# A change to a kernel

A Trainium2 kernel in Tile for eight cores. Each change is traced through the code before it is run; then its result is given, and at the end why.

## The inputs

From the reference program:

~~~python
D_MODEL = 1024
BATCH = 1
SEQ = 256
DEPTH = 4
N_MIXERS = 3
D_FF = 2816
CONV_WIDTH = 3
POOL_WINDOWS = (2, 4, 8, 16)
POOL_GROUPS = len(POOL_WINDOWS)
POOL_CH = D_MODEL // POOL_GROUPS
HEAD_DIM = 64
N_HEADS = D_MODEL // HEAD_DIM
N_KV_HEADS = 2
GQA_GROUP = N_HEADS // N_KV_HEADS
WINDOW = 128
BLOCK = 128
NUM_BUCKETS = 32
MAX_EXACT = NUM_BUCKETS // 2
MAX_DISTANCE = 128
EPS = 1e-6
N_A = (DEPTH + 2) // 3
N_B = (DEPTH + 1) // 3
N_C = DEPTH // 3
kernel_name = "interleaved_hybrid_conv_pool_swa_macaron"
_drawn_inputs = setup_float32
def setup_float32(seed: int = 0) -> dict:
    key = jax.random.key(0)
    ks = iter(jax.random.split(key, 32))
    def nrm(shape, scale):
        return jax.random.normal(next(ks), shape, jnp.float32) * scale
    def gain(shape):
        return 1.0 + nrm(shape, 0.1)
    qkv_w = (N_HEADS + 2 * N_KV_HEADS) * HEAD_DIM
    return {
        "x": nrm((BATCH, SEQ, D_MODEL), 1.0),
        "ffn1_norm": gain((DEPTH, D_MODEL)),
        "ffn1_w_in": nrm((DEPTH, D_MODEL, 2 * D_FF), D_MODEL ** -0.5),
        "ffn1_w_out": nrm((DEPTH, D_FF, D_MODEL), D_FF ** -0.5),
        "mix_norm": gain((DEPTH, D_MODEL)),
        "ffn2_norm": gain((DEPTH, D_MODEL)),
        "ffn2_w_in": nrm((DEPTH, D_MODEL, 2 * D_FF), D_MODEL ** -0.5),
        "ffn2_w_out": nrm((DEPTH, D_FF, D_MODEL), D_FF ** -0.5),
        "conv_w_in": nrm((N_A, D_MODEL, 3 * D_MODEL), D_MODEL ** -0.5),
        "conv_w": nrm((N_A, CONV_WIDTH, D_MODEL), CONV_WIDTH ** -0.5),
        "conv_w_out": nrm((N_A, D_MODEL, D_MODEL), D_MODEL ** -0.5),
        "pool_w": nrm((N_B, POOL_GROUPS, POOL_CH, POOL_CH), POOL_CH ** -0.5),
        "pool_b": nrm((N_B, D_MODEL), 0.02),
        "pool_scale": 0.5 + nrm((N_B, D_MODEL), 0.05),
        "attn_w_qkv": nrm((N_C, D_MODEL, qkv_w), D_MODEL ** -0.5),
        "attn_b_qkv": nrm((N_C, qkv_w), 0.02),
        "attn_q_norm": gain((N_C, HEAD_DIM)),
        "attn_k_norm": gain((N_C, HEAD_DIM)),
        "attn_sinks": nrm((N_C, N_HEADS), 0.5),
        "attn_w_o": nrm((N_C, N_HEADS * HEAD_DIM, D_MODEL), (N_HEADS * HEAD_DIM) ** -0.5),
        "attn_b_o": nrm((N_C, D_MODEL), 0.02),
        "rel_bias": nrm((NUM_BUCKETS, N_HEADS), 0.5),
    }
def setup_float32(seed=0):
    import zlib
    import numpy as np
    out = dict(_drawn_inputs(seed))
    spreads = {}
    factors = {'pool_b': 5.934,
     'attn_b_qkv': 3.533,
     'attn_q_norm': 3.162,
     'attn_k_norm': 3.825,
     'attn_sinks': 25.051,
     'attn_b_o': 3.751}
    for name, (base, spread) in spreads.items():
        noise = np.random.default_rng([zlib.crc32(name.encode()), seed]).standard_normal(out[name].shape)
        drawn = base * np.exp(spread * noise) if base else spread * noise
        out[name] = __import__('jax').numpy.asarray(drawn.astype(out[name].dtype))
    for name, factor in factors.items():
        out[name] = (out[name] * factor).astype(out[name].dtype)
    return out
def setup_inputs():
    return {k: jnp.asarray(v).astype(jnp.bfloat16) for k, v in setup_float32(0).items()}
~~~

## The kernel

This version passes the check below.

~~~python
import math
import numpy as np
from concourse import bass, mybir
BF = mybir.dt.bfloat16
F32 = mybir.dt.float32
AF = mybir.ActivationFunctionType
ALU = mybir.AluOpType
CORES = ("core_a", "core_b", "hbm")
NT = 128
FS = 352
EPS = 1e-6
NWB = 5
SDT = F32
WINS = (2, 4, 8, 16)
def input_shard_spec():
    return {
        "x": (None, None, CORES),
        "ffn1_w_out": (None, CORES, None),
        "ffn2_w_out": (None, CORES, None),
        "conv_w": (None, None, CORES),
        "conv_w_out": (None, None, CORES),
        "pool_w": (None, ("core_a", "core_b"), None, "hbm"),
        "pool_b": (None, CORES),
        "pool_scale": (None, CORES),
        "attn_sinks": (None, CORES),
        "attn_w_o": (None, None, CORES),
        "attn_b_o": (None, CORES),
        "rel_bias": (None, CORES),
    }
def _buckets(n):
    nf = np.maximum(n, 1).astype(np.float32)
    large = 16 + (np.log(nf / 16) / math.log(128 / 16) * 16).astype(np.int32)
    large = np.minimum(large, 31)
    return np.where(n < 16, n, large).astype(np.int32)
def _tables():
    ident = np.eye(128, dtype=np.float32)
    t = np.arange(128)
    bands = np.zeros((4, 128, 3, 128), np.float32)
    for g, w in enumerate(WINS):
        src, dst = t[:, None], t[None, :]
        own = ((src <= dst) & (src > dst - w)).astype(np.float32)
        prev = (src - 128 > dst - w).astype(np.float32)
        cnt = np.minimum(t + 1, w).astype(np.float32)[None, :]
        bands[g, :, 0] = own / cnt - ident
        bands[g, :, 1] = own / w - ident
        bands[g, :, 2] = prev / w
    d = np.arange(384) - 127
    ok = (d >= 0) & (d < 128)
    onehot = np.zeros((32, 384), np.float32)
    b = _buckets(np.clip(d, 0, 127))
    onehot[b[ok], np.arange(384)[ok]] = 1.0
    maskrow = np.where(ok, 0.0, -1e30).astype(np.float32)
    return ident, bands, onehot, np.stack([maskrow, maskrow])
ORDER = (
    "ABAAAAAABAAAABBABABAAAABBABBwwBBBAwwABBBBwwwwBAAAAAABABAAABBwwwBBAwABBBwwwBBwAABAAAAAAAAABBAAAAA"
    "BABBwBBBwwwBBBBBAABBBwwwwABBAABwwAAAAAAAABBAAAAABABBBBBAwwBABBBBBABBBAwwABBAAwwABwwBAAABAABBAAAA"
    "BAABBAAAAAwwwBABBwwBBBwwwBBBBBAABBBwABBAABwwwAAAwwwwAAAAABBAAAAABABBBBBBBBBBABABBBBBAAABBABwABww"
    "ABwAABAwABABwwwBAABBBAAAwwBAAAwwwAAAAABBAAAAAwwwBABBBBBBBBBBABABBBBBAAAwwwAAAwwwwAAAAABAAAAABwAB"
    "BBBBBBBBBBABBABBBBAAwwwwAAAABABwAAwABBwwBBAABBBBAABBAAAAAAAAABBAAAAABABBBBBBBBBBABABBBBBBB"
)
def kernel(tc, ins, outs):
    nc = tc.nc
    out = outs[0]
    G = [list(range(8))]
    ident_np, bands_np, onehot_np, mask_np = _tables()
    ident_d = nc.inline_tensor(ident_np, name="t_ident")
    bands_d = nc.inline_tensor(bands_np, name="t_bands")
    onehot_d = nc.inline_tensor(onehot_np, name="t_onehot")
    mask_d = nc.inline_tensor(mask_np, name="t_mask")
    from contextlib import ExitStack
    with ExitStack() as st:
        cpool = st.enter_context(tc.sbuf_pool(name="const", bufs=1))
        wpool = st.enter_context(tc.sbuf_pool(name="wts", bufs=1))
        xpool = st.enter_context(tc.sbuf_pool(name="xch", bufs=1))
        apool = st.enter_context(tc.sbuf_pool(name="act", bufs=2))
        psum = st.enter_context(tc.psum_pool(name="ps", bufs=1))
        dpool = st.enter_context(tc.tile_pool(name="dr", bufs=1, space=bass.MemoryType.DRAM))
        pid = nc.sync.partition_id()
        xin = cpool.tile([128, 2, 128], BF, name="xin")
        nc.scalar.dma_start(out=xin[:], in_=ins["x"][0].rearrange("(s p) c -> p s c", p=128))
        ident_f = cpool.tile([128, 128], F32, name="ident_f")
        nc.scalar.dma_start(out=ident_f[:], in_=ident_d[:, :])
        graw = cpool.tile([96, 128], BF, name="graw")
        for j, nm in enumerate(("ffn1_norm", "mix_norm", "ffn2_norm")):
            nc.scalar.dma_start(out=graw[j * 32:j * 32 + 32, :], in_=ins[nm].rearrange("l (k p) -> (l k) p", p=128))
        ident = cpool.tile([128, 128], BF, name="ident")
        nc.vector.tensor_copy(ident[:], ident_f[:])
        half = cpool.tile([128, 128], BF, name="half")
        nc.vector.tensor_scalar(half[:], ident_f[:], 0.5, None, ALU.mult)
        gain = cpool.tile([128, 3, 4, 8], F32, name="gain")
        ones_c = cpool.tile([128, 1], BF, name="ones_c")
        nc.vector.memset(ones_c[:], 1.0)
        negh = cpool.tile([128, 1], F32, name="negh")
        nc.vector.memset(negh[:], -0.5)
        zero = cpool.tile([128, 512], BF, name="zero")
        nc.vector.memset(zero[:], 0.0)
        dummy = cpool.tile([128, 1], F32, name="dummy")
        def preload(f):
            nc.scalar.activation(dummy[:], negh[:], f)
        preload(AF.Silu)
        ones_f = cpool.tile([128, 128], F32, name="ones_f")
        nc.vector.memset(ones_f[:], 1.0)
        ffn_w = {}
        def load_win(i, j, win, kc):
            src = ins["ffn1_w_in" if j == 0 else "ffn2_w_in"]
            for k in range(0, 8, kc):
                for gu in range(2):
                    nc.sync.dma_start(
                        out=win[:, k:k + kc, gu, :],
                        in_=src[i, k * 128:(k + kc) * 128, bass.ds(pid * FS + gu * 2816, FS)]
                        .rearrange("(k p) c -> p k c", p=128))
        def load_wout(i, j, wout, cuts, cs=(0, 1, 2), eng=None):
            so = ins["ffn1_w_out" if j == 0 else "ffn2_w_out"]
            for c in cs:
                kk = 128 if c < 2 else 96
                for lo, hi in zip(cuts[:-1], cuts[1:]):
                    (eng or nc.sync).dma_start(out=wout[:kk, c, lo:hi], in_=so[i, c * 128:c * 128 + kk, lo:hi])
        def ffn_bufs(i, j):
            n = len(ffn_w)
            if n < NWB:
                w = (wpool.tile([128, 8, 2, FS], BF, name=f"win{n}"), wpool.tile([128, 3, 1024], BF, name=f"wout{n}"))
            else:
                w = list(ffn_w.values())[n - NWB]
            ffn_w[i, j] = w
            return w
        def load_ffn(i, j):
            win, wout = ffn_bufs(i, j)
            load_win(i, j, win, 1)
            load_wout(i, j, wout, (0, 352, 704, 1024))
        conv_w = {}
        def load_conv(j):
            wi = wpool.tile([128, 3, 8, 128], BF, name=f"cwi{j}")
            wo = wpool.tile([128, 8, 128], BF, name=f"cwo{j}")
            for b in (1, 2, 0):
                for k in range(0, 8, 2):
                    nc.sync.dma_start(
                        out=wi[:, b, k:k + 2],
                        in_=ins["conv_w_in"][j, k * 128:(k + 2) * 128, bass.ds(pid * 128 + b * 1024, 128)].rearrange("(k p) c -> p k c", p=128))
            for k in range(0, 8, 2):
                nc.sync.dma_start(out=wo[:, k:k + 2], in_=ins["conv_w_out"][j, k * 128:(k + 2) * 128].rearrange("(k p) c -> p k c", p=128))
            conv_w[j] = (wi, wo)
        P, A = {}, {}
        def raw(name, shape, src, eng=None):
            b = cpool.tile(shape, BF, name=name + "_b")
            (eng or nc.sync).dma_start(out=b[:], in_=src)
            return b
        def load_small():
            kof = pid // 4 * 64
            bqkv = ins["attn_b_qkv"]
            ba_b = cpool.tile([128, 256], BF, name="ba_b")
            nc.sync.dma_start(out=ba_b[:, 0:128], in_=bqkv[:, bass.ds(pid * 128, 128)].to_broadcast([128, 128]))
            nc.sync.dma_start(out=ba_b[:, 128:192], in_=bqkv[:, bass.ds(kof + 1024, 64)].to_broadcast([128, 64]))
            nc.sync.dma_start(out=ba_b[:, 192:256], in_=bqkv[:, bass.ds(kof + 1152, 64)].to_broadcast([128, 64]))
            A["ba_b"] = ba_b
            band = cpool.tile([128, 3, 128], F32, name="band")
            nc.sync.dma_start(out=band[:], in_=bands_d[bass.ds(pid // 2, 1)].rearrange("o p k c -> p (o k) c"))
            A["band"] = band
        def load_vectors():
            eng = nc.gpsimd
            A["pb_b"] = raw("pb", [128, 1], ins["pool_b"].rearrange("o p -> p o"), eng)
            yield
            A["ps_b"] = raw("psc", [128, 1], ins["pool_scale"].rearrange("o p -> p o"), eng)
            yield
            A["bo_b"] = raw("abo", [128, 1], ins["attn_b_o"].rearrange("o p -> p o"), eng)
            yield
            A["sink_b"] = raw("sink", [128, 2], ins["attn_sinks"][:, :].to_broadcast([128, 2]), eng)
            yield
            A["rb_b"] = raw("rb", [32, 2], ins["rel_bias"][:, :], eng)
            yield
            gq_b = cpool.tile([128, 2], BF, name="gq_b")
            for h in range(2):
                eng.dma_start(out=gq_b[h * 64:h * 64 + 64, 0:1], in_=ins["attn_q_norm"].rearrange("o p -> p o"))
                yield
                eng.dma_start(out=gq_b[h * 64:h * 64 + 64, 1:2], in_=ins["attn_k_norm"].rearrange("o p -> p o"))
                yield
            A["gq_b"] = gq_b
            oh_f = cpool.tile([32, 384], F32, name="oh_f")
            eng.dma_start(out=oh_f[:], in_=onehot_d[:, :])
            yield
            mk = cpool.tile([2, 384], F32, name="mk")
            eng.dma_start(out=mk[:], in_=mask_d[:, :])
            A["oh_f"], A["mk"] = oh_f, mk
        vec_it = load_vectors()
        def load_pool():
            P["w"] = wpool.tile([128, 2, 128], BF, name="plw")
            nc.sync.dma_start(out=P["w"][:], in_=ins["pool_w"][0, 0].rearrange("(k p) c -> p k c", p=128))
        def load_attn():
            wqkv = ins["attn_w_qkv"]
            kof = pid // 4 * 64
            wa = wpool.tile([128, 8, 256], BF, name="awqkv")
            wo = wpool.tile([128, 8, 128], BF, name="awo")
            for k in range(0, 8, 2):
                ks = slice(k * 128, k * 128 + 256)
                nc.sync.dma_start(out=wa[:, k:k + 2, 0:128], in_=wqkv[0, ks, bass.ds(pid * 128, 128)].rearrange("(k p) c -> p k c", p=128))
                nc.sync.dma_start(out=wa[:, k:k + 2, 128:192], in_=wqkv[0, ks, bass.ds(kof + 1024, 64)].rearrange("(k p) c -> p k c", p=128))
                nc.sync.dma_start(out=wa[:, k:k + 2, 192:256], in_=wqkv[0, ks, bass.ds(kof + 1152, 64)].rearrange("(k p) c -> p k c", p=128))
            for k in range(0, 8, 2):
                nc.sync.dma_start(out=wo[:, k:k + 2], in_=ins["attn_w_o"][0, k * 128:k * 128 + 256].rearrange("(k p) c -> p k c", p=128))
            A.update(wa=wa, wo=wo)
            A["kT"] = cpool.tile([128, 2, 128], SDT, name="kT")
            A["v"] = cpool.tile([128, 2, 64], BF, name="vtok")
        def f32copy(name, b):
            f = cpool.tile(list(b.shape), F32, name=name)
            nc.vector.tensor_copy(f[:], b[:])
            return f
        def load_cw():
            A["cw_b"] = cpool.tile([128, 2, 3], BF, name="cw_b")
            for j in range(2):
                nc.sync.dma_start(out=A["cw_b"][:, j], in_=ins["conv_w"][j].rearrange("w p -> p w"))
        def tap_diags(j):
            if "cwf" not in A:
                A["cwf"] = f32copy("cwf", A["cw_b"])
                A["cw"] = cpool.tile([128, 2, 3, 128], BF, name="cw")
            for k in range(3):
                nc.vector.tensor_scalar(A["cw"][:, j, k], ident_f[:], A["cwf"][:, j, k:k + 1], None, ALU.mult)
        def prep_pool():
            P["b"], P["s"] = f32copy("pbf", A["pb_b"]), f32copy("psf", A["ps_b"])
            P["sb"] = cpool.tile([128, 1], F32, name="psb")
            nc.vector.tensor_tensor(P["sb"][:], P["b"][:], P["s"][:], ALU.mult)
        def prep1():
            A["bo"] = f32copy("abof", A["bo_b"])
            yield
            A["ba"] = f32copy("baf", A["ba_b"])
            yield
            nsink = cpool.tile([128, 2], F32, name="nsink")
            nc.vector.tensor_scalar(nsink[:], A["sink_b"][:], -1.0, None, ALU.mult)
            A["nsink"] = nsink
            A["sb"] = []
            for q in range(2):
                sb = cpool.tile([128, 2, 128 * (q + 1) + 1], F32, name=f"sb{q}")
                nc.vector.tensor_copy(sb[:, :, 128 * (q + 1):], nsink[:].unsqueeze(2))
                A["sb"].append(sb)
            yield
            gq_f = f32copy("gq_f", A["gq_b"])
            gqk = cpool.tile([128, 1], F32, name="gqk")
            nc.vector.scalar_tensor_tensor(gqk[:], gq_f[:, 0:1], -0.125, gq_f[:, 1:2], ALU.mult, ALU.mult)
            A["gqk"] = gqk
            yield
            oh = cpool.tile([32, 384], BF, name="oh")
            nc.vector.tensor_copy(oh[:], A["oh_f"][:])
            yield
            yield
            yield
            tp = psum.tile([2, 384], F32, name="tpt", tag="sm", bufs=2)
            nc.tensor.matmul(tp[:], A["rb_b"][:], oh[:], start=True, stop=True)
            yield
            tb = cpool.tile([2, 384], F32, name="tb")
            nc.vector.scalar_tensor_tensor(tb[:], tp[:], -1.0, A["mk"][:], ALU.mult, ALU.subtract)
            yield
            td = dpool.tile([2, 384], F32, name="td")
            nc.gpsimd.dma_start(out=td[:], in_=tb[:])
            A["td"] = td
        def load_bias():
            brev = cpool.tile([128, 2, 256], F32, name="brev")
            tda = A["td"][:]
            nc.gpsimd.dma_start(out=brev[:], in_=bass.AP(tda.tensor, tda.offset, [[1, 128], [384, 2], [1, 256]]))
            A["brev"] = brev
        def prep2():
            bias = cpool.tile([128, 2, 256], F32, name="bias")
            nc.vector.tensor_copy(bias[:], A["brev"][:, :, ::-1])
            A["bias"] = bias
        ev = [[xpool.tile([128, 8, NT], BF, name=f"ev{s}{b}") for b in range(2)] for s in range(2)]
        rv = [[xpool.tile([128, 8, NT], BF, name=f"rv{s}{b}") for b in range(2)] for s in range(2)]
        fin = [xpool.tile([128, 8, NT], BF, name=f"fin{s}") for s in range(2)]
        shared = [t[:] for l in ev + rv for t in l] + [t[:] for t in fin]
        bufs = {"ev": ev, "rv": rv}
        cnt = {}
        def nxt(kind, s):
            c = cnt.get((kind, s), 0)
            cnt[kind, s] = c + 1
            return bufs[kind][s][c % 2]
        w00 = ffn_bufs(0, 0)
        load_win(0, 0, w00[0], 2)
        load_wout(0, 0, w00[1], (0, 512, 1024))
        load_conv(0)
        load_cw()
        load_ffn(0, 1)
        load_ffn(1, 0)
        load_pool()
        load_small()
        load_ffn(1, 1)
        x = [None, None]
        sqh = [None, None]
        h = [None, None]
        rcol = [None, None]
        uT = [None, None]
        zbuf = {}
        pidv = nc.vector.partition_id()
        with tc.collective(replica_groups=G, shared_outs=shared, sems=80) as cc, \
                tc.manual_schedule(engines={mybir.EngineType.PE, mybir.EngineType.DVE, mybir.EngineType.Activation, mybir.EngineType.Pool}):
            semi = iter(cc.sems)
            def bcast(dst, src, **kw):
                sem = next(semi)
                inc = cc.remote_dma_broadcast_einops(dst, src, remote_sem=sem, **kw)
                cc.wait_inc(sem, inc, acquire=[dst])
            def pow_half(o, i):
                e = negh[:, :1] if o.shape[1] == 1 else negh[:, :1].to_broadcast([128, o.shape[1]])
                nc.gpsimd.tensor_tensor(o, i, e, ALU.pow)
            def gather(s, t):
                dst = nxt("ev", s)
                bcast(dst[:], t, repeat="R p f -> S p R f")
                h[s] = dst
            def newx(s, z, zscale=None):
                xs = apool.tile([128, NT], BF, name="xs", tag="xs", bufs=4)
                xn = apool.tile([128, NT], F32, name="xn", tag=f"xn{s}", bufs=2)
                for o in (xs, xn):
                    if zscale is None:
                        nc.vector.tensor_tensor(o[:], z, x[s][:], ALU.add)
                    else:
                        nc.vector.scalar_tensor_tensor(o[:], z, zscale, x[s][:], ALU.mult, ALU.add)
                    if o is xs:
                        gather(s, xs[:])
                x[s] = xn
            def add_bias(s, b):
                t = apool.tile([128, NT], F32, name="xb", tag=f"xb{s}", bufs=1)
                nc.scalar.activation(t[:], x[s][:], AF.Identity, bias=b)
                x[s] = t
            def squares(s, act_only=False):
                sq = apool.tile([128, 8, NT], BF, name="sqh", tag="sqh")
                nc.scalar.activation(sq[:, 0:4], h[s][:, 0:4], AF.Square)
                if act_only:
                    nc.scalar.activation(sq[:, 4:8], h[s][:, 4:8], AF.Square)
                else:
                    nc.vector.tensor_tensor(sq[:, 4:8], h[s][:, 4:8], h[s][:, 4:8], ALU.mult)
                sqh[s] = sq
            def get_rcol(s):
                mp = psum.tile([128, 1], F32, name="mp", tag="sm", bufs=2)
                for k in range(8):
                    nc.tensor.matmul(mp[:], sqh[s][:, k, :], ones_c[:], start=k == 0, stop=k == 7)
                t = apool.tile([128, 1], F32, name="rm", tag="rm")
                nc.vector.tensor_scalar(t[:], mp[:], 1.0 / 1024.0, EPS, ALU.mult, ALU.add)
                r = apool.tile([128, 1], F32, name="rcol", tag="rcol", bufs=4)
                pow_half(r[:], t[:])
                rcol[s] = r
            def scale_ops():
                for n, (kind, i, j) in enumerate(plan):
                    if kind == "ffn":
                        g, w = gain[:, 2 * j, i], ffn_w[i, j][0]
                        wk = [w[:, k] for k in range(8)]
                    elif kind == "conv":
                        g, w = gain[:, 1, i], conv_w[j][0]
                        wk = [w[:, :, k] for k in range(8)]
                    elif kind == "pool":
                        g = cpool.tile([128, 2], F32, name="pgain")
                        nc.vector.tensor_copy(g[:], gain[:, 1, i, bass.ds(pidv // 2 * 2, 2)])
                        wk = [P["w"][:, k] for k in range(2)]
                    else:
                        g, w = gain[:, 1, i], A["wa"]
                        wk = [w[:, k] for k in range(8)]
                    for k, t in enumerate(wk):
                        if n == 0 and k % 2:
                            nc.scalar.activation(t, t, AF.Copy, scale=g[:, k:k + 1])
                        else:
                            nc.vector.tensor_scalar(t, t, g[:, k:k + 1], None, ALU.mult)
                        yield n
            def ffn(s, i, j, last=False):
                win, wout = ffn_w[i, j]
                gt = apool.tile([128, 3, NT], BF, name="gt", tag="gt")
                gps, gs = [], []
                squares(s, (s, i, j) == (0, 0, 0))
                yield
                def up(c, part):
                    w = 128 if c < 2 else 96
                    if part == 0:
                        gps.append(psum.tile([128, 2, 128], F32, name="gp", tag="gu", bufs=3))
                    for k in range(part * 4, part * 4 + 4):
                        nc.tensor.matmul(gps[c][:, :, :w], h[s][:, k, :], win[:, k, :, c * 128:c * 128 + w], start=k == 0, stop=k == 7)
                def act(c):
                    w = 128 if c < 2 else 96
                    r, gp = rcol[s], gps[c]
                    sg = apool.tile([128, 128], F32, name="sg", tag="sg", bufs=4)
                    nc.scalar.activation(sg[:, :w], gp[:, 0, :w], AF.Silu, scale=r[:])
                    gg = apool.tile([128, 128], BF, name="g", tag="g", bufs=4)
                    nc.vector.scalar_tensor_tensor(gg[:, :w], gp[:, 1, :w], r[:], sg[:, :w], ALU.mult, ALU.mult)
                    gs.append(gg)
                def down(c):
                    kk = 128 if c < 2 else 96
                    for q in range(2):
                        nc.tensor.matmul(yp[q][:], gt[:kk, c, :], wout[:kk, c, q * 512:(q + 1) * 512], start=c == 0, stop=c == 2)
                if (s, i, j) == (0, 0, 0):
                    get_rcol(s)
                    for _ in vec_it:
                        pass
                    warm()
                    scale_to(0)
                    for c in range(3):
                        gps.append(psum.tile([128, 2, 128], F32, name="gp", tag="gu", bufs=3))
                    for k in range(8):
                        for c in range(3):
                            w = 128 if c < 2 else 96
                            nc.tensor.matmul(gps[c][:, :, :w], h[s][:, k, :], win[:, k, :, c * 128:c * 128 + w], start=k == 0, stop=k == 7)
                    act(0)
                    for _ in range(8):
                        yield
                else:
                    up(0, 0)
                    yield
                    up(0, 1)
                    yield
                    get_rcol(s)
                    yield
                    up(1, 0)
                    yield
                    up(1, 1)
                    yield
                    act(0)
                    yield
                    up(2, 0)
                    yield
                    up(2, 1)
                    yield
                act(1)
                act(2)
                yield
                def tr(c, eng):
                    w = 128 if c < 2 else 96
                    tp = psum.tile([128, NT], BF, name="tp", tag="sm" if c == 1 else "tr", bufs=2 if c == 1 else 1)
                    nc.tensor.transpose(tp[:w, :], gs[c][:, :w], ident[:])
                    if eng == "a":
                        nc.scalar.activation(gt[:w, c, :], tp[:w, :], AF.Copy)
                    else:
                        nc.vector.tensor_copy(gt[:w, c, :], tp[:w, :])
                tr(0, "a")
                yield
                tr(1, "v")
                yield
                yp = [psum.tile([128, 512], F32, name=f"yp{q}", tag=f"y{q}", bufs=1) for q in range(2)]
                down(0)
                yield
                tr(2, "a")
                yield
                down(1)
                yield
                down(2)
                yield
                ys = apool.tile([128, 8, NT], BF, name="ys", tag="ys")
                nc.vector.tensor_copy(ys[:, 0:4], yp[0][:].rearrange("p (a b) -> p a b", a=4))
                nc.scalar.activation(ys[:, 4:8], yp[1][:].rearrange("p (a b) -> p a b", a=4), AF.Copy)
                dst = nxt("rv", s)
                bcast(dst[:], ys[:], rearrange="R p S f -> S p R f")
                yield
                zp = psum.tile([128, NT], F32, name="zp", tag="sm", bufs=2)
                if last:
                    nc.tensor.matmul(zp[:], x[s][:], ident_f[:], start=True, stop=False)
                    for k in range(8):
                        nc.tensor.matmul(zp[:], half[:], dst[:, k, :], start=False, stop=k == 7)
                    yield
                    xo = apool.tile([128, NT], BF, name="xo", tag="yb")
                    nc.vector.tensor_copy(xo[:], zp[:])
                    bcast(fin[s][:], xo[:], repeat="R p f -> S p R f")
                    nc.sync.dma_start(out=out[0, s * 128:(s + 1) * 128, :], in_=fin[s][:].rearrange("p r f -> p (r f)"))
                    yield
                    return
                for k in range(8):
                    nc.tensor.matmul(zp[:], dst[:, k, :], half[:], start=k == 0, stop=k == 7)
                yield
                newx(s, zp[:])
                yield
            def proj(s, w):
                zp = psum.tile([128, NT], F32, name="zp", tag="sm", bufs=2)
                for k in range(8):
                    nc.tensor.matmul(zp[:], w[:, k, :], h[s][:, k, :], start=k == 0, stop=k == 7)
                return zp
            def conv(s, j):
                wi, wo = conv_w[j]
                if s == 0:
                    zb = cpool.tile([128, 2 + 2 * NT], BF, name=f"zb{j}")
                    nc.vector.memset(zb[:, 0:2], 0.0)
                    zbuf[j] = zb
                zb = zbuf[j]
                cp = psum.tile([128, 2, NT], F32, name="cp", tag="gu", bufs=3)
                squares(s)
                yield
                def mm(t, b):
                    for k in range(8):
                        nc.tensor.matmul(t, wi[:, b, k, :], h[s][:, k, :], start=k == 0, stop=k == 7)
                mm(cp[:, 0], 1)
                mm(cp[:, 1], 2)
                yield
                vs = apool.tile([128, NT], F32, name="vs", tag="vs")
                nc.scalar.activation(vs[:], cp[:, 1], AF.Copy)
                zr = apool.tile([128, NT], F32, name="zr", tag="zr")
                nc.vector.tensor_tensor(zr[:], cp[:, 0], vs[:], ALU.mult)
                yield
                get_rcol(s)
                if s == 0:
                    tap_diags(j)
                cw = A["cw"]
                yield
                cb = psum.tile([128, NT], F32, name="cb", tag="gu", bufs=3)
                mm(cb[:], 0)
                yield
                dg = apool.tile([128, NT], F32, name="dg", tag="dg")
                nc.vector.tensor_scalar(dg[:], ident_f[:], rcol[s][:], None, ALU.mult)
                yield
                rp = psum.tile([128, NT], F32, name="rp", tag="sm", bufs=2)
                nc.tensor.matmul(rp[:], ones_f[:], dg[:], start=True, stop=True)
                rb2 = apool.tile([128, NT], F32, name="rb2", tag="rb2")
                nc.scalar.activation(rb2[:], rp[:], AF.Square)
                rb = apool.tile([128, NT], F32, name="rbc", tag="rbc")
                nc.scalar.activation(rb[:], rp[:], AF.Copy)
                yield
                o = 2 + s * NT
                nc.vector.tensor_tensor(zb[:, o:o + NT], zr[:], rb2[:], ALU.mult)
                yield
                bw = apool.tile([128, NT], F32, name="bw", tag="bw")
                nc.vector.tensor_tensor(bw[:], cb[:], rb[:], ALU.mult)
                yield
                tap = psum.tile([128, NT], F32, name="tap", tag="sm", bufs=2)
                for k in range(3):
                    nc.tensor.matmul(tap[:], cw[:, j, k, :], zb[:, o - 2 + k:o - 2 + k + NT], start=k == 0, stop=k == 2)
                yb = apool.tile([128, NT], BF, name="yb", tag="yb")
                nc.vector.tensor_tensor(yb[:], tap[:], bw[:], ALU.mult)
                gather(s, yb[:])
                yield
                zp = proj(s, wo)
                yield
                newx(s, zp[:])
                yield
            def poolmix(s):
                squares(s)
                yield
                hn = apool.tile([128, 2, NT], BF, name="hn", tag="hn")
                nc.vector.tensor_copy(hn[:], h[s][:, bass.ds(pidv // 2 * 2, 2), :])
                up = psum.tile([128, NT], F32, name="utp", tag="gu", bufs=3)
                for k in range(2):
                    nc.tensor.matmul(up[:], hn[:, k, :], P["w"][:, k, :], start=k == 0, stop=k == 1)
                yield
                get_rcol(s)
                add_bias(s, P["sb"][:])
                yield
                u = cpool.tile([128, NT], F32, name=f"uT{s}")
                nc.vector.tensor_scalar(u[:], up[:], rcol[s][:], None, ALU.mult)
                uT[s] = u
                yield
                zp = psum.tile([128, NT], F32, name="zp", tag="sm", bufs=2)
                band = A["band"]
                if s == 0:
                    nc.tensor.matmul(zp[:], u[:], band[:, 0, :], start=True, stop=True)
                else:
                    nc.tensor.matmul(zp[:], u[:], band[:, 1, :], start=True, stop=False)
                    nc.tensor.matmul(zp[:], uT[0][:], band[:, 2, :], start=False, stop=True)
                yield
                newx(s, zp[:], P["s"][:])
                yield
            def attn(s):
                nk = s + 1
                nw = nk * 128
                squares(s)
                yield
                qk = psum.tile([128, 256], F32, name="qk", tag="gu", bufs=3)
                for k in range(8):
                    nc.tensor.matmul(qk[:], h[s][:, k, :], A["wa"][:, k, :], start=k == 0, stop=k == 7)
                yield
                get_rcol(s)
                add_bias(s, A["bo"][:])
                if s == 0:
                    preload(AF.Exp)
                yield
                t = apool.tile([128, 4, 64], F32, name="qkv", tag="qkv")
                tf = t[:].rearrange("p a b -> p (a b)")
                nc.vector.scalar_tensor_tensor(tf, qk[:], rcol[s][:], A["ba"][:], ALU.mult, ALU.add)
                nc.scalar.activation(A["v"][:, s, :], t[:, 3, :], AF.Copy)
                sq = apool.tile([128, 3, 64], F32, name="qsq", tag="qsq")
                me = apool.tile([128, 3], F32, name="me", tag="me")
                for c in range(3):
                    nc.vector.tensor_tensor_reduce(sq[:, c], t[:, c], t[:, c], 1.0 / 64.0, EPS, ALU.mult, ALU.add, me[:, c:c + 1])
                rs = apool.tile([128, 3], F32, name="rs", tag="rs")
                pow_half(rs[:], me[:])
                yield
                qn = apool.tile([128, 4, 64], F32, name="qn", tag="qn")
                nc.scalar.activation(qn[:, 2:4], t[:, 2:3].to_broadcast([128, 2, 64]), AF.Copy, scale=rs[:, 2:3])
                nc.vector.tensor_tensor(qn[:, 0:2], t[:, 0:2], rs[:, 0:2].unsqueeze(2).to_broadcast([128, 2, 64]), ALU.mult)
                yield
                qT = apool.tile([128, NT], SDT, name="qT", tag="qT")
                for c in range(2):
                    qp = psum.tile([128, NT], F32, name="qp", tag="sm", bufs=2)
                    nc.tensor.transpose(qp[:], qn[:, 2 - 2 * c:4 - 2 * c].rearrange("p a b -> p (a b)"), ident_f[:])
                    if c == 1:
                        nc.scalar.activation(qT[:], qp[:], AF.Copy)
                    else:
                        nc.vector.tensor_scalar(A["kT"][:, s, :], qp[:], A["gqk"][:], None, ALU.mult)
                yield
                sc = [psum.tile([128, 256], F32, name=f"sc{hh}", tag=f"y{hh}", bufs=1) for hh in range(2)]
                for hh in range(2):
                    ps_ = slice(hh * 64, hh * 64 + 64)
                    nc.tensor.matmul(sc[hh][:, :nw], qT[ps_, :], A["kT"][ps_, 0:nk, :], start=True, stop=True)
                sb = A["sb"][s]
                nm = apool.tile([128, 2], F32, name="nm", tag="nm")
                den = apool.tile([128, 2], F32, name="den", tag="den")
                pe = apool.tile([128, 2, 257], F32, name="pe", tag="pe")
                ri = apool.tile([128, 2], F32, name="ri", tag="ri")
                pn = apool.tile([128, 2, 256], BF, name="pn", tag="pn")
                for hh in range(2):
                    nc.vector.tensor_tensor_reduce(sb[:, hh, :nw], sc[hh][:, :nw], A["bias"][:, hh, 256 - nw:], 1.0, A["nsink"][:, hh:hh + 1], ALU.add, ALU.min, nm[:, hh:hh + 1])
                yield
                for hh in range(2):
                    nc.scalar.activation(pe[:, hh, :nw + 1], sb[:, hh, :], AF.Exp, scale=-1.0, bias=nm[:, hh:hh + 1], accum_out=den[:, hh:hh + 1])
                if s == 1:
                    preload(AF.Silu)
                yield
                nc.vector.reciprocal(ri[:], den[:])
                for hh in range(2):
                    nc.vector.tensor_scalar(pn[:, hh, :nw], pe[:, hh, :nw], ri[:, hh:hh + 1], None, ALU.mult)
                yield
                pt = psum.tile([128, 4, 128], BF, name="pt", tag="gu", bufs=3)
                for hh in range(2):
                    for kb in range(nk):
                        nc.tensor.transpose(pt[:, hh * nk + kb, :], pn[:, hh, kb * 128:(kb + 1) * 128], ident[:])
                pts = apool.tile([128, 4, 128], BF, name="pts", tag="pts")
                nc.vector.tensor_copy(pts[:, :2 * nk], pt[:, :2 * nk])
                yield
                op = psum.tile([128, NT], F32, name="op", tag="sm", bufs=2)
                for hh in range(2):
                    for kb in range(nk):
                        nc.tensor.matmul(op[hh * 64:hh * 64 + 64, :], A["v"][:, kb, :], pts[:, hh * nk + kb, :], start=kb == 0, stop=kb == nk - 1)
                ob = apool.tile([128, NT], BF, name="ob", tag="yb")
                nc.vector.tensor_copy(ob[:], op[:])
                gather(s, ob[:])
                yield
                zp = proj(s, A["wo"])
                yield
                newx(s, zp[:])
                yield
            def warm():
                wp = psum.tile([128, 512], F32, name="warm", tag="y0", bufs=1)
                for _ in range(4):
                    nc.tensor.matmul(wp[:], ident[:], zero[:], start=True, stop=True)
            def start(s):
                if s == 0:
                    for _ in range(5):
                        next(vec_it)
                tp = psum.tile([128, NT], BF, name="xt", tag="tr", bufs=1)
                nc.tensor.transpose(tp[:], xin[:, s], ident[:])
                xs = apool.tile([128, NT], BF, name="xs", tag="xs", bufs=4)
                nc.vector.tensor_copy(xs[:], tp[:])
                gather(s, xs[:])
                xn = apool.tile([128, NT], F32, name="xn", tag=f"xn{s}", bufs=2)
                nc.vector.tensor_copy(xn[:], tp[:])
                x[s] = xn
                if s == 1:
                    for _ in range(3):
                        next(vec_it)
                if s == 0:
                    gp = psum.tile([128, 96], BF, name="gt_ps", tag="tr", bufs=1)
                    nc.tensor.transpose(gp[:], graw[:], ident[:96, :96])
                    nc.vector.tensor_copy(gain[:].rearrange("p a b c -> p (a b c)"), gp[:])
                yield
            plan = []
            for i in range(4):
                plan += [("ffn", i, 0), (("conv", "pool", "attn", "conv")[i], i, i // 3), ("ffn", i, 1)]
            def hooks(n):
                if n == 3:
                    load_ffn(2, 0)
                    load_attn()
                    load_conv(1)
                    load_ffn(2, 1)
                elif n == 4:
                    prep_pool()
                elif n == 6:
                    for _ in prep_it:
                        pass
                    load_bias()
                elif n == 7:
                    prep2()
            def hooks1(n):
                if n == 4:
                    load_ffn(3, 0)
                elif n == 6:
                    load_ffn(3, 1)
            sc_it = scale_ops()
            done = [0]
            upto = []
            for p in plan:
                upto.append((upto[-1] if upto else 0) + (2 if p[0] == "pool" else 8))
            def scale_one():
                if done[0] < upto[-1]:
                    next(sc_it)
                    done[0] += 1
            def scale_to(n):
                while done[0] < upto[n]:
                    scale_one()
            def program(s):
                yield from start(s)
                for n, (kind, i, j) in enumerate(plan):
                    if s == 0:
                        if n > 0:
                            scale_to(n)
                        hooks(n)
                    else:
                        hooks1(n)
                    if kind == "ffn":
                        body = ffn(s, i, j, n == len(plan) - 1)
                    else:
                        body = {"conv": lambda: conv(s, j), "pool": lambda: poolmix(s), "attn": lambda: attn(s)}[kind]()
                    for _ in body:
                        if s == 0 and n == 5:
                            next(prep_it, None)
                        yield
            prep_it = prep1()
            progs = [program(0), program(1)]
            for q in ORDER:
                if q == "w":
                    scale_one()
                else:
                    next(progs["AB".index(q)])
            for p in progs:
                assert next(p, "end") == "end"
~~~

## The check

Each version is built for the chip and then run in the instruction-level simulator with its race detector on. The run must end, and the outputs must be finite and agree with the reference within bounds. A version can fail by a data race, a semaphore race, a deadlock, NaN or inf, wrong values, a read of memory that it has not written, or a refusal by the build. The simulator fills memory that was never written with NaN and refuses most reads of bytes that still belong to an earlier tile. Tile gives a tile its slot at its first write; tiles of one tag take their slots in the order in which the code first writes them, while other ready work may be reordered; a deadlock over slots is found when the kernel is built.

## Change 1, to the kernel above

~~~diff
--- before.py
+++ after.py
@@ -80,26 +80,27 @@
         nc.scalar.dma_start(out=xin[:], in_=ins["x"][0].rearrange("(s p) c -> p s c", p=128))
         ident_f = cpool.tile([128, 128], F32, name="ident_f")
         nc.scalar.dma_start(out=ident_f[:], in_=ident_d[:, :])
-        graw = cpool.tile([96, 128], BF, name="graw")
+        graw = [cpool.tile([32, 128], BF, name="graw0"), cpool.tile([64, 128], BF, name="graw1")]
         for j, nm in enumerate(("ffn1_norm", "mix_norm", "ffn2_norm")):
-            nc.scalar.dma_start(out=graw[j * 32:j * 32 + 32, :], in_=ins[nm].rearrange("l (k p) -> (l k) p", p=128))
-        ident = cpool.tile([128, 128], BF, name="ident")
-        nc.vector.tensor_copy(ident[:], ident_f[:])
-        half = cpool.tile([128, 128], BF, name="half")
-        nc.vector.tensor_scalar(half[:], ident_f[:], 0.5, None, ALU.mult)
-        gain = cpool.tile([128, 3, 4, 8], F32, name="gain")
+            dst = graw[0][:] if j == 0 else graw[1][j * 32 - 32:j * 32, :]
+            nc.scalar.dma_start(out=dst, in_=ins[nm].rearrange("l (k p) -> (l k) p", p=128))
+        zero = cpool.tile([128, 512], BF, name="zero")
+        nc.vector.memset(zero[:], 0.0)
         ones_c = cpool.tile([128, 1], BF, name="ones_c")
         nc.vector.memset(ones_c[:], 1.0)
+        gain = cpool.tile([128, 3, 4, 8], F32, name="gain")
         negh = cpool.tile([128, 1], F32, name="negh")
         nc.vector.memset(negh[:], -0.5)
-        zero = cpool.tile([128, 512], BF, name="zero")
-        nc.vector.memset(zero[:], 0.0)
         dummy = cpool.tile([128, 1], F32, name="dummy")
         def preload(f):
             nc.scalar.activation(dummy[:], negh[:], f)
         preload(AF.Silu)
         ones_f = cpool.tile([128, 128], F32, name="ones_f")
         nc.vector.memset(ones_f[:], 1.0)
+        ident = cpool.tile([128, 128], BF, name="ident")
+        nc.vector.tensor_copy(ident[:], ident_f[:])
+        half = cpool.tile([128, 128], BF, name="half")
+        nc.vector.tensor_scalar(half[:], ident_f[:], 0.5, None, ALU.mult)
         ffn_w = {}
         def load_win(i, j, win, kc):
             src = ins["ffn1_w_in" if j == 0 else "ffn2_w_in"]
@@ -348,7 +349,7 @@
                         g, w = gain[:, 1, i], A["wa"]
                         wk = [w[:, k] for k in range(8)]
                     for k, t in enumerate(wk):
-                        if n == 0 and k % 2:
+                        if n == 0 and k in (2, 6):
                             nc.scalar.activation(t, t, AF.Copy, scale=g[:, k:k + 1])
                         else:
                             nc.vector.tensor_scalar(t, t, g[:, k:k + 1], None, ALU.mult)
@@ -378,14 +379,16 @@
                     for q in range(2):
                         nc.tensor.matmul(yp[q][:], gt[:kk, c, :], wout[:kk, c, q * 512:(q + 1) * 512], start=c == 0, stop=c == 2)
                 if (s, i, j) == (0, 0, 0):
-                    get_rcol(s)
-                    for _ in vec_it:
-                        pass
-                    warm()
-                    scale_to(0)
                     for c in range(3):
                         gps.append(psum.tile([128, 2, 128], F32, name="gp", tag="gu", bufs=3))
                     for k in range(8):
+                        scale_one()
+                        if k == 3:
+                            get_rcol(s)
+                            for _ in vec_it:
+                                pass
+                        elif k < 7:
+                            warm(1, 256)
                         for c in range(3):
                             w = 128 if c < 2 else 96
                             nc.tensor.matmul(gps[c][:, :, :w], h[s][:, k, :], win[:, k, :, c * 128:c * 128 + w], start=k == 0, stop=k == 7)
@@ -622,29 +625,33 @@
                 yield
                 newx(s, zp[:])
                 yield
-            def warm():
-                wp = psum.tile([128, 512], F32, name="warm", tag="y0", bufs=1)
-                for _ in range(4):
-                    nc.tensor.matmul(wp[:], ident[:], zero[:], start=True, stop=True)
+            wp = psum.tile([128, 512], F32, name="warm", tag="y0", bufs=1)
+            def warm(n, w=512):
+                for _ in range(n):
+                    nc.tensor.matmul(wp[:, :w], zero[:, :128], zero[:, :w], start=True, stop=True)
+            def get_gain(j):
+                n = 32 << j
+                gp = psum.tile([128, 64], BF, name="gt_ps", tag="sm", bufs=2)
+                nc.tensor.transpose(gp[:, :n], graw[j][:], ident[:n, :n])
+                nc.vector.tensor_copy(gain[:, j:2 * j + 1].rearrange("p a b c -> p (a b c)"), gp[:, :n])
             def start(s):
                 if s == 0:
-                    for _ in range(5):
+                    for _ in range(0):
                         next(vec_it)
+                    warm(4)
                 tp = psum.tile([128, NT], BF, name="xt", tag="tr", bufs=1)
                 nc.tensor.transpose(tp[:], xin[:, s], ident[:])
                 xs = apool.tile([128, NT], BF, name="xs", tag="xs", bufs=4)
                 nc.vector.tensor_copy(xs[:], tp[:])
                 gather(s, xs[:])
+                if s == 0:
+                    get_gain(0)
                 xn = apool.tile([128, NT], F32, name="xn", tag=f"xn{s}", bufs=2)
                 nc.vector.tensor_copy(xn[:], tp[:])
                 x[s] = xn
+                warm(3)
                 if s == 1:
-                    for _ in range(3):
-                        next(vec_it)
-                if s == 0:
-                    gp = psum.tile([128, 96], BF, name="gt_ps", tag="tr", bufs=1)
-                    nc.tensor.transpose(gp[:], graw[:], ident[:96, :96])
-                    nc.vector.tensor_copy(gain[:].rearrange("p a b c -> p (a b c)"), gp[:])
+                    get_gain(1)
                 yield
             plan = []
             for i in range(4):
~~~

### Trace

1. The diff, hunk by hunk.
 - Setup: `graw` [96,128] becomes `graw0` [32,128] and `graw1` [64,128], filled by three DMAs. The `zero`, `ones_c`, `gain`, `negh`, `ident` and `half` lines are reordered.
 - `scale_ops`: ScalarE takes k in (2, 6) of the first plan entry, where it took odd k.
 - `ffn` first block: `get_rcol`, the drain of `vec_it`, `warm` and the eight scalings move inside the k loop; tags `gu`, `sm`, `y0`.
 - `warm`/`start`: one `wp` tile (tag `y0`) is shared by all warm calls, with operands from `zero`. `get_gain(j)` uses tag `sm` in place of `tr`. The early `next(vec_it)` calls go.

2. Setup order. `preload(AF.Silu)` reads `negh`, and `nc.vector.memset(negh[:], -0.5)` still stands above it. `ident` and `half` are written from `ident_f`, whose DMA stands above; no line between the old and new place reads either of them. `zero` is now the first memset. Every first reader still follows its writer, and Tile tracks those dependencies.

3. Rows of `graw`. j=0: `graw[0][:]`, 32 rows (4 layers x 8 chunks). j=1: rows `1*32-32=0` to 32 of `graw1`. j=2: rows 32 to 64. All 32 and all 64 rows are written. The added footprint is 256 B per partition. Large items: wpool 5*(11264+6144)+16384+512+6144 = 110080 B, xpool 20480 B, act about 40 KB, const about 25 KB, near 196 KB against roughly 208 KiB. The growth is harmless.

4. `get_gain(0)`: n = 32; `gp[:, :32]` receives the transpose of [32,128] with `ident[:32, :32]`, both bf16, into a bf16 PSUM tile. The copy goes to `gain[:, 0:1]`, 1*4*8 = 32 columns. `get_gain(1)`: n = 64, to `gain[:, 1:3]`, 64 columns, with mix rows first (index 1) and ffn2 rows next (index 2). This matches `gain[:, 2 * j, i]` for ffn and `gain[:, 1, i]` for mixers. The Trainium skill says a PE transpose of 2-byte elements writes slots in pairs; counts 32 and 64 are even, unit step, so each element lands in place. Only the written columns are read.

5. Is `gain` read before it is written? ORDER begins "ABAAAAAAB". First A: `start(0)` with `get_gain(0)`. First B: `start(1)` with `get_gain(1)`. Second A: `squares`. Third A: the fused block, whose `scale_one` reads `gain[:, 0, 0]`. No `w` comes earlier. Both halves exist before any reader.

6. Does `wp` collide with `yp0` on tag `y0`, bufs=1? Writes to `wp`: `warm(4)` and `warm(3)` in `start(0)`, `warm(3)` in `start(1)`, then `warm(1, 256)` at k = 0, 1, 2, 4, 5, 6. The first `yp` write is `down(0)`, many yields later in program 0, and program 1's comes later still. So `wp` is first written and last written before any other `y0` tile is touched. The handle lives on in a closure, but the release depends on its accessors, and no access follows. No cycle arises from this slot, and none of its bytes is touched after `yp0` takes it.

7. Operands of `warm`. `zero[:, :128]` is a [128,128] bf16 stationary operand and `zero[:, :w]` a [128,512] or [128,256] moving one; the output is up to 512 fp32, one bank exactly. `zero` is finite and fully memset. Nothing reads `wp`, and all its writers are on TensorE.

8. Could `warm` or `get_rcol` in the middle of the open groups damage them? At k=0 the three `gps` tiles start in three banks (`gu`, bufs=3). `warm` has start=True, and the Trainium skill's PSUM page says `first_mm` clears bits over its own 2 KiB bank only. `wp` is in the `y0` bank and `mp` in an `sm` bank. Pool sum: sm 2 + gu 3 + y0 1 + y1 1 + tr 1 = 8 banks, each tile in its own. The groups at k=1..7 keep accumulating with their bits set; closed.

9. Slots of `sm`. Order of first writes: `gt_ps` (j=0), `gt_ps` (j=1), then `mp`. `mp` needs the first slot back, which the VectorE copy of `get_gain(0)` frees; that copy stands earlier in VectorE's order than anything waiting on `mp`. For `tr`: `xt` of s=1 needs `xt` of s=0 released by the `xs` and `xn` copies. VectorE order is xs, gain copy, xn. The gain copy waits only for TensorE's transpose, which precedes the second `xt`. `warm(3)` waits on nothing but `zero`. No loop.

10. Run the fused loop.
 - k=0: `scale_one` (VectorE, `win[:, 0]`), `warm`, three matmuls with start.
 - k=2: ScalarE scales `win[:, 2]` in place, after the two Square passes of `squares(s, True)`.
 - k=3: scale; `get_rcol` issues eight matmuls over `sqh`, a VectorE `tensor_scalar`, and the Pool pow; then `vec_it` is drained.
 - k=7: the scale makes done[0]=8 = upto[0], then stop=True. Neither warm nor drain runs.
 Each k's matmuls follow the scale of that same `win[:, k]`, so unscaled weights are not read. Eight calls match eight slices, so the next `scale_one` after the loop begins at the conv entry as before.
 VectorE's rm op waits on TensorE's `mp` group, which waits on `sqh` and on matmuls for k=0..2, themselves waiting on `h[s]` and on earlier VectorE and ScalarE scales. No cross wait points forward.

11. `rcol[s]` is set at k=3 and first read in `act(0)` after the loop. `r` has bufs=4 and its Pool writer is issued before the ScalarE reader.

12. `vec_it`: formerly five plus three steps early, now `range(0)` and none, then `for _ in vec_it: pass` at k=3 exhausts it. No later `next(vec_it)` remains without a default, so no StopIteration. `A["pb_b"]` is first needed by `prep_pool` at plan entry 4, and `A["bo_b"]`, `A["sink_b"]`, `A["gq_b"]`, `A["oh_f"]` and `A["mk"]` by `prep1` at entry 5. All are filled at entry 0. About ten small DMAs now sit together on the gpsimd queue behind the pow; at most 128 rows each, with Tile's completion waits on the readers.

13. Names: `warm`, `wp`, `get_gain`, `scale_one`, `done` and `upto` are bound in `kernel` before the first `next(progs[...])`; `ffn` sees them by closure. The bcast calls are neither added nor removed, so the draw on `sems=80` and the wait pairing hold.

14. Weighing. The riskiest new access is the long-lived `wp` in the single `y0` slot; it is closed by every `warm` call preceding the first `down(0)` in ORDER. Next is `gain` split over two programs, closed by the leading "AB". No fault was met on any path, so a pass is forecast.

Verdict before the run: it passes the check (chance of passing: 90 in 100).

### Result

The version passed the check.

## Why change 1 passed

A near version deadlocked:

~~~text
concourse.bass_interp.DeadlockException: Deadlock detected!
Tile gt_ps_291 (needed by I-292, InstMatmult from kernel.py::635) is waiting for a slot of tag 'tr' of pool 'ps' (bufs=1); all of that tag's slots are held by xt_285.
If the tiles on a line above must be live at the same time, raise bufs= for their tag or give some of them another tag.
Core 0, ins I-293, InstTensorCopy from kernel.py::636 deadlocked waiting for instruction I-292, InstMatmult from kernel.py::635 to complete in instruction I-293
Core 0, ins I-295, InstTensorCopy from kernel.py::650 deadlocked waiting for instruction I-293, InstTensorCopy from kernel.py::636 to start in instruction I-295
[cut]
~~~

From that version to this one:

~~~diff
--- before.py
+++ after.py
@@ -632,5 +632,5 @@
             def get_gain(j):
                 n = 32 << j
-                gp = psum.tile([128, 64], BF, name="gt_ps", tag="tr", bufs=1)
+                gp = psum.tile([128, 64], BF, name="gt_ps", tag="sm", bufs=2)
                 nc.tensor.transpose(gp[:, :n], graw[j][:], ident[:n, :n])
                 nc.vector.tensor_copy(gain[:, j:2 * j + 1].rearrange("p a b c -> p (a b c)"), gp[:, :n])
~~~

The easiest place to break is `get_gain(0)`, which now sits between the two reads of `xt` in `start(0)`. The VectorE order is `nc.vector.tensor_copy(xs[:], tp[:])`, the gain copy, then `nc.vector.tensor_copy(xn[:], tp[:])`. The `xt` tile therefore holds the single slot of `tr` until the last of these.

The line that keeps this right is `gp = psum.tile([128, 64], BF, name="gt_ps", tag="sm", bufs=2)`. With it, the transpose for j=0 takes a free `sm` slot and waits for no release.

The near version differs only in `tag="tr", bufs=1`. Its message says gt_ps_291, needed by I-292, waits for a `tr` slot held by xt_285. I-293, the copy in `get_gain`, waits for I-292, and I-295 waits for I-293 to start. I-295 is given at line 650, which, counted from the transpose at line 635, is the `xn` copy, the last reader of `xt`, so the release never comes.

The rule comes from the message and the code: under the manual VectorE order, a tile must not need a slot whose last reader is queued behind that tile's own consumer. The kernel before the change also used `tr`, but its gain block stood after the `xn` copy. That order protected it.

The trace in hindsight. The forecast was right. Step 9 decided it: it puts `gt_ps` on `sm`, gives the VectorE order "xs, gain copy, xn", and finds that the gain copy waits only for its transpose. It does not say that `tr` would have closed a loop there, and step 14 ranks `wp` as the riskiest access instead.

Recounted: the weights pool is 110080 B, the exchange pool 20480 B, the PSUM banks 2+3+1+1+1 = 8, and the gain columns 32 and 64.

The pass settles the doubts about `wp` in the `y0` slot, the split `gain` and the late `vec_it` drain, for the simulator only. Behaviour on a chip: not run.

To carry over. When a PSUM tile is moved between two readers of another tile on an engine with a fixed order, check that its tag has a slot free without the later reader. With one slot shared by both tiles, and the moved tile's own consumer queued ahead of that later reader, the build deadlocks.
